# A tail of whole-array, row-half and column-half matmuls after the second FFN, written into four rotating PSUM banks

A Trainium2 kernel in Tile, reviewed for correctness before it was run.

## The reference

~~~python
import math
import jax, jax.numpy as jnp
from jax import lax
import numpy as np
D_MODEL = 1024
BATCH = 1
SEQ = 512
DEPTH = 1
HEAD_DIM = 64
N_HEADS_FOX = 8
N_HEADS_DSA = 8
N_IDX_HEADS = 8
IDX_DIM = 64
TOPK_MAX = 256
Q_BLOCK = 128
N_BUCKETS = 32
MAX_DISTANCE = 128
D_FF = 2816
EPS = 1e-6
NEG_INF = -1e30
FOX_W = N_HEADS_FOX * HEAD_DIM
DSA_W = N_HEADS_DSA * HEAD_DIM
IDX_Q_W = N_IDX_HEADS * IDX_DIM
IN_SPLITS = (FOX_W, FOX_W, FOX_W, N_HEADS_FOX,
             DSA_W, HEAD_DIM, HEAD_DIM,
             IDX_Q_W, IDX_DIM, N_IDX_HEADS,
             D_MODEL, D_MODEL)
IN_WIDTH = 3 * FOX_W + N_HEADS_FOX + DSA_W + 2 * HEAD_DIM + IDX_Q_W + IDX_DIM + N_IDX_HEADS + 2 * D_MODEL
kernel_name = "hybrid_fox_dsa_macaron_gated"
def rms_norm(x, g):
    xf = x.astype(jnp.float32)
    y = xf * lax.rsqrt(jnp.mean(xf * xf, axis=-1, keepdims=True) + EPS)
    return (y * g.astype(jnp.float32)).astype(x.dtype)
def swiglu_ffn(x, g, w_gate, w_up, w_down):
    h = rms_norm(x, g)
    return (jax.nn.silu(h @ w_gate) * (h @ w_up)) @ w_down
def t5_causal_bucket(rel):
    max_exact = N_BUCKETS // 2
    relf = jnp.maximum(rel, 1).astype(jnp.float32)
    large = max_exact + (jnp.log(relf / max_exact) / math.log(MAX_DISTANCE / max_exact)
                         * (N_BUCKETS - max_exact)).astype(jnp.int32)
    large = jnp.minimum(large, N_BUCKETS - 1)
    return jnp.where(rel < max_exact, rel, large)
def split_columns(z):
    outs, off = [], 0
    for w in IN_SPLITS:
        outs.append(z[..., off:off + w])
        off += w
    return outs
def fox_attention(q, k, v, log_f):
    S = q.shape[1]
    cum = jnp.cumsum(log_f, axis=1).transpose(0, 2, 1)
    scale = HEAD_DIM ** -0.5
    outs = []
    for start in range(0, S, Q_BLOCK):
        end = start + Q_BLOCK
        logits = jnp.einsum('bqhd,bkhd->bhqk', q[:, start:end], k[:, :end]).astype(jnp.float32) * scale
        logits = logits + cum[:, :, start:end, None] - cum[:, :, None, :end]
        qpos = jnp.arange(start, end)[:, None]
        kpos = jnp.arange(end)[None, :]
        logits = jnp.where(kpos <= qpos, logits, NEG_INF)
        p = jax.nn.softmax(logits, axis=-1).astype(v.dtype)
        outs.append(jnp.einsum('bhqk,bkhd->bqhd', p, v[:, :end]))
    return jnp.concatenate(outs, axis=1)
def dsa_attention(q, k, v, q_idx, k_idx, w_idx, rel_bias):
    S = q.shape[1]
    topk = min(TOPK_MAX, S // 4)
    scale = HEAD_DIM ** -0.5
    idx_scale = IDX_DIM ** -0.5
    w = w_idx.astype(jnp.float32) * (N_IDX_HEADS ** -0.5)
    gather = jax.vmap(lambda arr, ind: arr[ind])
    outs = []
    for start in range(0, S, Q_BLOCK):
        end = start + Q_BLOCK
        n_keys = min(S, max(end, topk))
        qpos = jnp.arange(start, end)
        kpos = jnp.arange(n_keys)
        causal = kpos[None, :] <= qpos[:, None]
        s_idx = jax.nn.relu(jnp.einsum('bqhd,bkd->bqhk', q_idx[:, start:end],
                                       k_idx[:, :n_keys]).astype(jnp.float32) * idx_scale)
        score = jnp.einsum('bqhk,bqh->bqk', s_idx, w[:, start:end])
        score = jnp.where(causal[None], score, NEG_INF)
        _, sel = lax.top_k(score, topk)
        valid = sel <= qpos[None, :, None]
        k_sel = gather(k, sel)
        v_sel = gather(v, sel)
        logits = jnp.einsum('bqhd,bqkd->bhqk', q[:, start:end], k_sel).astype(jnp.float32) * scale
        bucket = t5_causal_bucket(jnp.maximum(qpos[None, :, None] - sel, 0))
        bias = rel_bias.astype(jnp.float32)[bucket]
        logits = logits + bias.transpose(0, 3, 1, 2)
        logits = jnp.where(valid[:, None], logits, NEG_INF)
        p = jax.nn.softmax(logits, axis=-1).astype(v.dtype)
        outs.append(jnp.einsum('bhqk,bqkd->bqhd', p, v_sel))
    return jnp.concatenate(outs, axis=1)
def setup_inputs(seed: int = 0) -> dict:
    key = jax.random.key(seed)
    ks = jax.random.split(key, 24)
    f32 = jnp.float32
    def dense(k, fan_in, fan_out):
        return jax.random.normal(k, (fan_in, fan_out), f32) * fan_in ** -0.5
    def gain(k, n):
        return 1.0 + 0.02 * jax.random.normal(k, (n,), f32)
    return {
        "x": jax.random.normal(ks[0], (BATCH, SEQ, D_MODEL), f32),
        "ffn1_norm": gain(ks[1], D_MODEL),
        "ffn1_w_gate": dense(ks[2], D_MODEL, D_FF),
        "ffn1_w_up": dense(ks[3], D_MODEL, D_FF),
        "ffn1_w_down": dense(ks[4], D_FF, D_MODEL),
        "mix_norm": gain(ks[5], D_MODEL),
        "w_in": dense(ks[6], D_MODEL, IN_WIDTH),
        "b_forget": 1.0 + 0.1 * jax.random.normal(ks[7], (N_HEADS_FOX,), f32),
        "fox_q_norm": gain(ks[8], HEAD_DIM),
        "fox_k_norm": gain(ks[9], HEAD_DIM),
        "dsa_q_norm": gain(ks[10], HEAD_DIM),
        "dsa_k_norm": gain(ks[11], HEAD_DIM),
        "rel_bias": 0.5 * jax.random.normal(ks[12], (N_BUCKETS, N_HEADS_DSA), f32),
        "w_branch_a": dense(ks[13], FOX_W, D_MODEL),
        "w_branch_b": dense(ks[14], DSA_W, D_MODEL),
        "w_out": dense(ks[15], D_MODEL, D_MODEL),
        "ffn2_norm": gain(ks[16], D_MODEL),
        "ffn2_w_gate": dense(ks[17], D_MODEL, D_FF),
        "ffn2_w_up": dense(ks[18], D_MODEL, D_FF),
        "ffn2_w_down": dense(ks[19], D_FF, D_MODEL),
    }
def reference(x, ffn1_norm, ffn1_w_gate, ffn1_w_up, ffn1_w_down, mix_norm, w_in, b_forget,
              fox_q_norm, fox_k_norm, dsa_q_norm, dsa_k_norm, rel_bias,
              w_branch_a, w_branch_b, w_out, ffn2_norm, ffn2_w_gate, ffn2_w_up, ffn2_w_down):
    B, S, _ = x.shape
    for _layer in range(DEPTH):
        x = x + 0.5 * swiglu_ffn(x, ffn1_norm, ffn1_w_gate, ffn1_w_up, ffn1_w_down)
        h = rms_norm(x, mix_norm)
        (fq, fk, fv, ff, dq, dk, dv, iq, ik, iw, ga, gb) = split_columns(h @ w_in)
        fq = rms_norm(fq.reshape(B, S, N_HEADS_FOX, HEAD_DIM), fox_q_norm)
        fk = rms_norm(fk.reshape(B, S, N_HEADS_FOX, HEAD_DIM), fox_k_norm)
        fv = fv.reshape(B, S, N_HEADS_FOX, HEAD_DIM)
        log_f = jax.nn.log_sigmoid((ff + b_forget).astype(jnp.float32))
        o_a = fox_attention(fq, fk, fv, log_f).reshape(B, S, FOX_W)
        dq = rms_norm(dq.reshape(B, S, N_HEADS_DSA, HEAD_DIM), dsa_q_norm)
        dk = rms_norm(dk, dsa_k_norm)
        iq = iq.reshape(B, S, N_IDX_HEADS, IDX_DIM)
        o_b = dsa_attention(dq, dk, dv, iq, ik, iw, rel_bias).reshape(B, S, DSA_W)
        merged = jax.nn.sigmoid(ga) * (o_a @ w_branch_a) + jax.nn.sigmoid(gb) * (o_b @ w_branch_b)
        x = x + merged @ w_out
        x = x + 0.5 * swiglu_ffn(x, ffn2_norm, ffn2_w_gate, ffn2_w_up, ffn2_w_down)
    return x
_drawn_inputs = setup_inputs
def setup_inputs(seed=0):
    import zlib
    import numpy as np
    out = dict(_drawn_inputs(seed))
    spreads = {}
    factors = {'ffn1_norm': 4.753,
     'mix_norm': 4.041,
     'b_forget': 4.808,
     'fox_q_norm': 8.0,
     'fox_k_norm': 8.0,
     'dsa_q_norm': 8.0,
     'dsa_k_norm': 8.0,
     'ffn2_norm': 7.522,
     'rel_bias': 3.072}
    for name, (base, spread) in spreads.items():
        noise = np.random.default_rng([zlib.crc32(name.encode()), seed]).standard_normal(out[name].shape)
        drawn = base * np.exp(spread * noise) if base else spread * noise
        out[name] = __import__('jax').numpy.asarray(drawn.astype(out[name].dtype))
    for name, factor in factors.items():
        out[name] = (out[name] * factor).astype(out[name].dtype)
    return out
~~~

## The kernel before

This version passed the check below.

Parts that the change does not touch are left out, as marked.

~~~python
from contextlib import ExitStack, nullcontext
from itertools import chain, cycle
import numpy as np
import concourse.bass as bass
import concourse.tile as tile
from concourse import mybir
from concourse.masks import make_identity
from concourse._compat import with_exitstack
F32 = mybir.dt.float32
F32R = mybir.dt.float32r
AF = mybir.ActivationFunctionType
OP = mybir.AluOpType
AX = mybir.AxisListType
PSUM = bass.MemoryType.PSUM
P = 128
T = 512
NT = T // P
D = 1024
KD = D // P
DFF = 2816
KF = DFF // P
FILL = (2.1, 2.3, 2.0, 2.0, 1.7, 1.7, 1.7, 1.7, 2.0, 2.0, 1.4, 1.5, 1.2, 1.2, 1.9, 2.3)
FILL_LAST = 0.8
FILL_IX = 0.5
TOPK_PRE, TOPK_BEAT = 1.3, 1
W_COLS, W_AT = 1088, 8
EARLY_GATES = 4
MM = 0.64
WARM = 7
H = 8
DH = 64
TOPK = 128
EPS = 1e-6
BIG = 1e30
S_W = 208
GA = ("g_ffn1", "g_mix", "g_ffn2")
QUEUES = {
    "PE": """
        0:716 7:3 0:213 7 0:191 7:6 0:42 3:6 0:12 8:5 0:126 8 0:82 4:2 0:176 11:3 0:40 8:2 0:16 3 0:28 8:6 19:3 0:8 11:3
        17:6 0:13 9:2 0 8:2 0:5 3:5 11:5 0:3 8:4 15:7 0:11 4 0 3 9:2 0:6 3 0:23 8:3 0:57 6:2 0:33""",
# ... lines 41 to 63 left out
GROUPS = ((0, 8), (8, 16), (16, 22))
PLAIN = {1: 6, 2: 0}
HT = T // 2
HK = KD // 2
@with_exitstack
def tile_hybrid_layer(ctx: ExitStack, tc: tile.TileContext, a: dict):
    nc = tc.nc
    V, S, G, PE = nc.vector, nc.scalar, nc.gpsimd, nc.tensor
    by_hand = ExitStack()
    by_hand.enter_context(tc.manual_schedule(engines={mybir.EngineType.PE}))
    const = ctx.enter_context(tc.tile_pool(name="const", bufs=1))
    xpool = ctx.enter_context(tc.tile_pool(name="xpool", bufs=1))
    wpool = ctx.enter_context(tc.tile_pool(name="wpool", bufs=3))
    tmp = ctx.enter_context(tc.tile_pool(name="tmp", bufs=6))
    small = ctx.enter_context(tc.tile_pool(name="small", bufs=4))
    psum = ctx.enter_context(tc.tile_pool(name="psum", bufs=1, space=PSUM))
    acc_tags = [cycle(("acc0", "acc1", "acc2"))]
    def acc_tile(name, tag=None):
        return psum.tile([P, T], F32, tag=tag or next(acc_tags[0]), name=name)
    def tmp_tile(name):
        return tmp.tile([P, T], F32, tag="t", name=name)
    ones = const.tile([P, P], F32, name="ones")
    G.memset(ones, 1.0)
    idle = psum.tile([P, T], F32, tag="pt", bufs=2, name="idle")
    for _ in range(WARM):
        PE.matmul(idle[:, 0:P], ones, ones, start=True, stop=True)
    ident = const.tile([P, P], F32, name="ident")
    make_identity(nc, ident)
    trin = const.tile([P, P], F32, name="trin")
# ... lines 93 to 95 left out
    cpos = const.tile([P, P], F32, name="cpos")
# ... lines 97 to 99 left out
    nhalf = const.tile([P, 8], F32, name="nhalf")
    G.memset(nhalf, -0.5)
    gains = const.tile([P, 3, KD], F32, name="gains")
    x = [const.tile([P, T], F32, name=f"x{d}") for d in range(KD)]
    hg = const.tile([P, 4], F32, name="hg")
    bf = const.tile([P, H], F32, name="bf")
    xh, xl = [None] * KD, [None] * KD
    def stream(i, dtype, name):
        return xpool.tile([P, 2 * T], dtype, tag=f"X{i}", name=name)
    ssq = [None]
    lo_eng, added, hold = [V], [], [None]
    first = None
    raw_tags = cycle(("ra", "rb", "rc"))
    def raw_tile(tag):
        return wpool.tile([P, 1024], F32, tag=tag, bufs=1, name=tag)
    def split_w(raw, f=1024, at=0):
        wh, wl = (wpool.tile([P, W_COLS], F32R, tag=nm, name=nm)[:, at:at + 1024] for nm in ("wh", "wl"))
# ... lines 117 to 120 left out
    def load_w(src, n, m, raw=None, at=0, by_dma=False):
        f = n * m
        if raw is None:
            raw = raw_tile(next(raw_tags))
        wh, wl = (wpool.tile([P, W_COLS], F32R, tag=nm, name=nm)[:, at:at + 1024] for nm in ("wh", "wl"))
        with tc.high_priority(offset=1 if first else 30):
# ... lines 127 to 135 left out
    def mm3(out, lh, ll, rh, rl, start, stop, **more):
        PE.matmul(out, lh, rh, start=start, stop=False, **more)
        PE.matmul(out, lh, rl, start=False, stop=False, **more)
        PE.matmul(out, ll, rh, start=False, stop=stop, **more)
    def queue_up(traced):
        ends = {i.engine: i for i in traced}
        for name, runs in QUEUES.items():
# ... lines 143 to 147 left out
            for i, after in zip(queue[1:], queue):
                tc.add_manual_dep(i, after.name, mybir.DependencyInfo(
# ... lines 150 to 164 left out
    def square(d):
        sq = tmp.tile([P, T], F32, tag="ssq", bufs=1, name="ssq") if d == 0 else tmp_tile("sq")
# ... lines 167 to 174 left out
    def norm_stats():
        ps = psum.tile([P, T], F32, tag="pt", bufs=2, name="ps_ssq")
        for t in range(NT):
            PE.matmul(ps[:, t:t + 1], ssq[0][:, t * P:(t + 1) * P], ones[:, 0:1], start=True, stop=True)
        v = small.tile([P, NT], F32, tag="v", name="v")
        V.tensor_scalar(v, ps[:, 0:NT], 1.0 / D, EPS, op0=OP.mult, op1=OP.add)
        r = small.tile([P, NT], F32, tag="rstd", bufs=2, name="rstd")
        G.tensor_tensor(r, v, nhalf[:, 0:NT], op=OP.pow)
        yield r
        pb = psum.tile([P, T], F32, tag="pt", bufs=2, name="ps_rb")
        for t in range(NT):
            PE.transpose(pb[:, t * P:(t + 1) * P], r[:, t:t + 1].to_broadcast([P, P]), ident)
        rb = tmp.tile([P, T], F32, tag="rb", bufs=1, name="rb")
        V.tensor_copy(rb, pb)
# ... lines 189 to 201 left out
    def merge_in(d, ps, neg, lows, parts):
        k, g = d % HK, gains[:, 2, d:d + 1]
        lo, hi = slice(0, HT), slice(HT, T)
        cast = done = None
        def behind(ins):
# ... lines 207 to 212 left out
        if d < HK:
# ... lines 214 to 220 left out
            return None
        (xn, ta), tb = lows[k], tmp_tile("tb")
        V.tensor_add(x[d][:, hi], ps[:, hi], x[d][:, hi])
        first = V.scalar_tensor_tensor(tb[:, lo], x[d][:, hi], neg, ta[:, lo], op0=OP.mult, op1=OP.subtract)
        with behind(first):
            V.tensor_add(x[d][:, lo], ps[:, lo], x[d][:, lo])
        h, l = parts["tb"]
        cast = S.copy(h[:, lo], tb[:, lo])
        V.scalar_tensor_tensor(ta[:, hi], x[d][:, hi], g, xn[:, hi], op0=OP.mult, op1=OP.subtract)
        done = V.tensor_sub(l[:, lo], tb[:, lo], h[:, lo].bitcast(F32))
        with behind(done):
            V.scalar_tensor_tensor(tb[:, hi], x[d][:, lo], neg, tb[:, lo], op0=OP.mult, op1=OP.subtract)
        split_to(parts["ta"], ta, done)
        split_to([z[:, hi] for z in parts["tb"]], tb[:, hi], done)
        scaled(*parts["b2"], slice(0, T))
        with behind(cast):
            sq = square(d)
# ... lines 238 to 240 left out
    def halves(pool):
        pool.tile([P, 8], F32, name="pad")
        return {nm: [pool.tile([P, HK * cols], F32R, name=nm + i).rearrange("p (k t) -> p k t", k=HK) for i in "hl"]
                for nm, cols in (("b1", HT), ("tb", T), ("ta", T), ("b2", T))}
    def ffn(n, nxt, parts=lambda d: [slice(0, T)], ops=None, behind=None):
        wg, wu, wp, wd = (a.get(f"w_{nm}{n}") for nm in ("gate", "up", "pair", "down"))
        merged = ops is not None
        plains = PLAIN[n]
        with ExitStack() as ffn_ctx:
            ap = ffn_ctx.enter_context(tc.tile_pool(name=f"ffn{n}", bufs=1))
            act = {}
            if merged:
                ap.tile([P, 56], F32, name="pad")
            else:
                ops = halves(ffn_ctx.enter_context(tc.tile_pool(name=f"halves{n}", bufs=1)))
            def part(nm, k):
                return [t[:, k] for t in ops[nm]]
            def act_tiles(f):
                q, lo = f // 2, next(lo for lo, hi in GROUPS if lo <= f < hi)
                j = q - lo // 2
                if q not in act:
                    act[q] = ([ap.tile([P, 2 * T], F32R, tag=f"a{j}{i}", name=f"a{i}") for i in "hl"]
# ... lines 263 to 280 left out
            def combine(k):
                xn = ap.tile([P, 2 * T], F32, tag="rd", name="xn")
# ... lines 283 to 286 left out
                yield
                ta, tb = tmp_tile("ta"), tmp_tile("tb")
                V.tensor_sub(ta[:, :HT], lo[:, :HT], lo[:, HT:])
                V.scalar_tensor_tensor(tb[:, :HT], ta[:, :HT], -1.0, hi[:, HT:], op0=OP.mult, op1=OP.subtract)
                V.tensor_sub(ta[:, HT:], hi[:, HT:], lo[:, HT:])
                V.scalar_tensor_tensor(tb[:, HT:], tb[:, :HT], -1.0, hi[:, :HT], op0=OP.mult, op1=OP.subtract)
                split_to(part("tb", k), tb)
                yield
                split_to(part("ta", k), ta)
                split_to(part("b2", k), hi)
                yield
            def moving(nm, half):
                sl = slice(half * HT, half * HT + HT)
                return [t if nm == "b1" else t[:, :, sl] for t in ops[nm]]
            combos = None if merged else chain(*(combine(k) for k in range(HK)))
            held, pair0, rbs = [], [], []
            stats = norm_stats()
            mid = {5: lambda: next(stats), 7: lambda: held.append(next(stats))}
            class Step:
                ahead = 3
# ... lines 307 to 315 left out
            def run_gate(f):
                def run(w):
                    spare = psum.tile([P, T], F32, tag="s", bufs=2, name="pg2") if (n, f) == (1, 2) else None
                    pg[0] = fm_product(w, "pg", ps=spare)
                return run
            def run_up(f):
                def run(w):
                    if f == 1:
                        pu = fm_product(w, "pu", mid, psum.tile([P, T], F32, tag="s", bufs=2, name="pu1"))
# ... lines 325 to 333 left out
            def pair_steps(q, last):
# ... lines 335 to 349 left out
                def gu_tile():
                    return stream(2 + next(gu_at), F32, "gu").rearrange("p (m t) -> p m t", m=2)
                def split_a():
                    t["s1"] = stream(0, F32, "s1")
# ... lines 354 to 373 left out
                def run_a(w):
                    t["A"] = acc_tile("pA")
                    product(t["A"], w, moving("b1", 0), True)
                    t["c1"] = tmp_tile("c1")
                    S.copy(t["c1"], t["A"])
                def run_s2(w):
                    t["B"] = acc_tile("pB")
                    product(t["B"], w, moving("tb", 0), True)
                    if merged and q == 0:
                        next(stats)
                    t["u2"] = tmp_tile("u2")
                    V.tensor_add(t["u2"], t["B"], t["c1"])
                def run_s1(w):
                    t["C"] = acc_tile("pC")
                    product(t["C"], w, moving("ta", 0), True)
                def run_s3(w):
                    product(t["B"], w, moving("ta", 1), False)
                    if merged and q == 0:
                        held.append(next(stats))
                        rbs.append(ap.tile([P, T], F32, name="rbh"))
                        S.mul(rbs[0], held[0], 0.5)
# ... lines 395 to 401 left out
                def run_d(w):
                    product(t["B"], w, moving("tb", 1), False)
                    V.scalar_tensor_tensor(t["gu2"][:, :, :HT], view(t["B"]), -1.0, view(t["c1"]), op0=OP.mult, op1=OP.subtract)
                    finish(2 * q + 1, t["gu2"])
# ... lines 406 to 417 left out
            def run_down(d, lo, hi, open_downs):
# ... lines 419 to 433 left out
                def run(w):
                    if d < 2:
                        ps = acc_tile("pd")
                        products(w, ps, order[:-2], slice(0, T))
                        open_downs.append((d, w, ps))
                        if d == 1:
                            for e, w, ps in open_downs:
                                products(w, ps, order[-2:], slice(0, T))
                                update(e, ps, slice(0, T))
                        return
                    for cols in parts(d) if end else [slice(0, T)]:
                        ps = acc_tile("pd")[:, cols]
                        products(w, ps, order, cols)
                        update(d, ps, cols)
                return run
            steps = []
            gu_at = cycle(range(4))
            for lo, hi in GROUPS:
                for f in range(lo, min(hi, plains)):
# ... lines 453 to 459 left out
            if first:
                pg[0], pu = acc_tile("pg"), acc_tile("pu")
                for ks in ((0, 1), (2, 3), (4, 5), (6, 7)):
                    for k in ks:
                        for ps, w in zip((pg[0], pu), first):
                            PE.matmul(ps, w[k][0], xh[k], start=k == 0, stop=False)
                        for ps, w in zip((pg[0], pu), first):
                            PE.matmul(ps, w[k][1], xh[k], start=False, stop=False)
                    for k in ks:
                        for ps, w in zip((pg[0], pu), first):
                            PE.matmul(ps, w[k][0], xl[k], start=False, stop=k == KD - 1)
                pair0.extend((pg[0], pu))
            queue = [(i, ld) for i, st in enumerate(steps) for ld in st.loads]
            ws, used = {}, [*(next(raw_tags) for _ in range(3)), "rd", "re"] if merged else []
            def load():
                i, (key, f, src) = queue.pop(0)
# ... lines 476 to 478 left out
                t = ap.tile([P, 1024], F32, tag=tag, name=tag) if tag in ("rd", "re") else raw_tile(tag)
# ... lines 480 to 499 left out
            for i, st in enumerate(steps):
# ... lines 501 to 503 left out
                if rbs and combos:
                    for _ in range(2):
                        if next(combos, "end") == "end":
                            combos = None
                            free.add("rd")
                            break
    first = [[], []]
    with tc.tile_pool(name="begin", bufs=1) as bp, tc.manual_schedule(
            engines={mybir.EngineType.SP, mybir.EngineType.Activation, mybir.EngineType.DVE}):
        raws = {}
        def fetch(src, lo, hi, eng=nc.sync):
            raws[src, lo] = raw = bp.tile([P, 1024], F32, name=f"{src}{lo}")[:, :(hi - lo) * P]
# ... lines 516 to 518 left out
        def split_both(lo):
            for src in ("w_gate1", "w_up1"):
                parts = [bp.tile(list(raws[src, lo].shape), F32R, name=f"{src}{lo}{i}") for i in "hl"]
# ... lines 522 to 542 left out
        both, prepped = {lo: split_both(lo) for lo in (0, 2, 4)}, [prep(d, 0) for d in range(KD)]
        next(both[0])
        next(prepped[0])
        next(both[0])
        next(prepped[1])
        for d in (0, 1):
            next(prepped[d], 0)
        for lo, ds in ((2, (2, 3)), (4, (4, 5, 6, 7))):
            for _ in range(2):
                next(both[lo])
            for d in ds:
                for _ in range(2):
                    next(prepped[d], 0)
        add_square(0)
    nc.sync.dma_start(hg, a["hgain"])
    nc.sync.dma_start(bf, a["bforget"])
    gq = const.tile([P, 2], F32, name="gq")
    ffn(1, lambda d, cols: (list(prep(d, 1)), add_square(d)))
    with ExitStack() as merge_ctx, ExitStack() as mix_ctx, ExitStack() as att_ctx:
        mp = mix_ctx.enter_context(tc.tile_pool(name="mix", bufs=1))
        at = att_ctx.enter_context(tc.tile_pool(name="att", bufs=1))
# ... lines 564 to 569 left out
        sg = at.tile([P, NT, S_W - 128], F32, name="sg")
        sd = [at.tile([P, NT, 2, DH], F32, tag="cb", bufs=2, name="sd") for _ in range(2)]
        dkh = at.tile([P, T], F32R, name="dkh")
        dkl = at.tile([P, T], F32R, name="dkl")
        dvv = at.tile([P, NT, P], F32R, name="dvv")
        cum = at.tile([P, NT, H], F32, name="cum")
        ncum = at.tile([P, NT, H], F32, name="ncum")
        dram = att_ctx.enter_context(tc.tile_pool(name="dram", bufs=1, space=bass.MemoryType.DRAM))
        cum_rows = dram.tile([H, T], F32, name="cum_rows")
        wi = at.tile([P, NT, H], F32, name="wi")
        sc = [None] + [at.tile([P, P * (i + 1)], F32, name=f"sc{i}") for i in range(1, NT)]
# ... lines 581 to 586 left out
        def qk_scale(src, nh):
            sq = mp.tile([P, T], F32, tag="sqh", bufs=2, name="sqh")
            S.activation(sq[:, :nh * DH], src, AF.Square)
            ss = small.tile([P, 8], F32, tag="ss", name="ss")
            V.tensor_reduce(ss[:, :nh], sq[:, :nh * DH].rearrange("p (h d) -> p h d", d=DH), axis=AX.X, op=OP.add)
            ins = V.tensor_scalar(ss[:, :nh], ss[:, :nh], 1.0 / DH, EPS, op0=OP.mult, op1=OP.add)
            mark(ins, 3.5)
            r = small.tile([P, 8], F32, tag="rh", name="rh")
            G.tensor_tensor(r[:, :nh], ss[:, :nh], nhalf[:, :nh], op=OP.pow)
            return r
        def transposed(cols, name, tag=None):
            ps = acc_tile(name, tag) if tag else psum.tile([P, T], F32, tag="pt", bufs=2, name=name)
            for t in range(NT):
                PE.transpose(ps[:, t * P:(t + 1) * P], cols(t), ident)
            return ps
        def stack_split(ps, nm):
            out = []
            for hf in range(2):
                own, oth = sides(hf)
                st = at.tile([P, T], F32R, tag=nm[hf], bufs=2, name="st")
# ... lines 607 to 610 left out
        def sides(hf):
            return slice(hf * DH, hf * DH + DH), slice(DH - hf * DH, P - hf * DH)
        def split_own(ps, g, own, hi, lo):
            S.mul(hi, ps[own], g[own])
            mark(V.scalar_tensor_tensor(lo, ps[own], g[own], hi.bitcast(F32), op0=OP.mult, op1=OP.subtract), 1.0)
        def stack_mm(out, st, k, i, n):
            b = slice(i * P, (i + 1) * P)
            PE.matmul(out[:, :n], st[:, b], k[0][:, :n], start=True, stop=False)
            PE.matmul(out[:, :n], st[:, b], k[1][:, :n], start=False, stop=True)
        def fm_proj(w, moving, kn, done):
            def run():
# ... lines 622 to 655 left out
        def small_done(ps):
            nonlocal rt
            rt = next(norm)
            for t in range(NT):
                p = ps[t // 2][:, t % 2]
                S.mul(sd[1][:, t], p[:, None, DH:2 * DH].to_broadcast([P, 2, DH]), rt[:, t:t + 1])
                S.mul(sg[:, t], p[:, 128:S_W], rt[:, t:t + 1])
                S.mul(sd[0][:, t], p[:, None, 0:DH].to_broadcast([P, 2, DH]), rt[:, t:t + 1])
                V.tensor_scalar(wi[:, t], sg[:, t, 72:80], rt[:, t:t + 1], DH ** -0.5 * H ** -0.5,
                                op0=OP.mult, op1=OP.mult)
        def iq_done(ps):
            iq.extend(stack_split(ps, ("qh", "ql") if len(iq) < 4 else ("ph", "pl")))
        def normed(key):
            def done(ps):
                out = []
                for b in range(2):
                    kn = mp.tile([P, T], F32, tag="tn", bufs=8, name="kn")
# ... lines 673 to 675 left out
                    r = qk_scale(kn, H)
                    kh = kn.rearrange("p (h d) -> p h d", d=DH)
                    G.tensor_mul(kh, kh, r[:, :, None].to_broadcast([P, H, DH]))
                    out.append(kv)
                tn[key] = out
            return done
        def values(hf):
            def done(ps):
                for t in range(NT):
                    vt = mp.tile([P, 4, P], F32R, tag=f"r{2 * t + hf}", name="fv")
                    src = ps[t // 2][:, t % 2].rearrange("p (h d) -> p h d", d=DH)
                    S.mul(vt[:, :, 0:DH], src, rt[:, t:t + 1])
                    mark(V.scalar_tensor_tensor(vt[:, :, DH:P], src, rt[:, t:t + 1], vt[:, :, 0:DH].bitcast(F32),
                                                op0=OP.mult, op1=OP.subtract), 1.5)
                    fv[t, hf] = vt
            return done
        def keep_branch(ps):
            t = mp.tile([P, T], F32, tag=f"r{len(pA)}", name="pA")
            S.copy(t, ps)
            pA.append(t)
        def keep_gate(ps):
            g = mp.tile([P, T], F32, tag="tn", bufs=8, name="ga")
            V.tensor_mul(g, ps, rb)
            ga.append(g)
        def keep_gate_b(ps):
            g = mp.tile([P, T], F32, tag="kh" if len(gb) < 3 else "kl", bufs=3, name="gb")
            V.tensor_mul(g, ps, rb)
            gb.append(g)
        def tm256(name, n, done):
            return tm_proj([weight(a[name][n][:, 4 * c:4 * c + 4], 4, 256, W_AT, True) for c in range(2)], 256, done)
        oA = ([mp.tile([P, T], F32R, tag=f"oh{c}", name="oAh") for c in range(4)],
              [mp.tile([P, T], F32R, tag=f"ol{c}", name="oAl") for c in range(4)])
# ... lines 708 to 717 left out
        class Products:
            def __init__(self):
                self.at, self.gen, self.debt, self.total = 0, None, 0.0, 0.0
            def step(self):
                while self.at < len(units):
                    if self.gen is None:
                        self.gen = units[self.at]()
                    us = next(self.gen, None)
                    if us is not None:
                        self.total += us
# ... lines 728 to 742 left out
        prod.finish(2)
        rb = next(norm)
        ikh = mp.tile([P, T], F32R, tag="kh", bufs=3, name="ikh")
        ikl = mp.tile([P, T], F32R, tag="kl", bufs=3, name="ikl")
# ... lines 747 to 758 left out
        def forget():
            z = small.tile([P, NT, H], F32, tag="z", bufs=1, name="z")
            V.tensor_add(z, sg[:, :, 64:72], bf[:, None, :].to_broadcast([P, NT, H]))
            na = small.tile([P, NT, H], F32, tag="na", bufs=1, name="na")
            V.scalar_tensor_tensor(na, z, -1.0, z, op0=OP.mult, op1=OP.min)
            e = small.tile([P, NT, H], F32, tag="e", bufs=1, name="e")
            S.activation(e, na, AF.Exp)
            u1 = small.tile([P, NT, H], F32, tag="u1", bufs=1, name="u1")
            V.tensor_scalar(u1, e, 1.0, None, op0=OP.add)
            ln = small.tile([P, NT, H], F32, tag="ln", bufs=1, name="ln")
            S.activation(ln, u1, AF.Ln)
            cr = small.tile([P, NT, H], F32, tag="cr", bufs=1, name="cr")
# ... lines 771 to 775 left out
            lf = small.tile([P, NT, H], F32, tag="lf", bufs=1, name="lf")
            V.scalar_tensor_tensor(lf, z, 0.0, ln, op0=OP.min, op1=OP.subtract)
            yield
            pc = psum.tile([P, T], F32, tag="s", bufs=2, name="pc")
            for t in range(NT):
                for j in range(t + 1):
                    PE.matmul(pc[:, t * H:(t + 1) * H], trin if j == t else ones, lf[:, j], start=(j == 0), stop=(j == t))
            V.tensor_copy(cum, pc[:, :NT * H].rearrange("p (t h) -> p t h", t=NT))
            mark(V.tensor_scalar(ncum, cum, -1.0, None, op0=OP.mult), 0.5)
            yield
            ps = psum.tile([P, T], F32, tag="s", bufs=2, name="ps_ct")
            for t in range(NT):
                PE.transpose(ps[0:H, t * P:(t + 1) * P], cum[:, t], ident)
            cum_t = mp.tile([P, T], F32, tag="sqh", bufs=2, name="cum_t")[0:H]
            S.copy(cum_t, ps[0:H])
            S.dma_start(cum_rows, cum_t)
        def topk_steps():
            for r in range(TOPK // 8):
                for i in range(1, NT):
                    m8 = small.tile([P, 8], F32, tag="m8", bufs=6, name="m8")
# ... lines 796 to 805 left out
        def topk_run(n):
# ... lines 807 to 810 left out
            with nullcontext():
                while topk_debt >= 1:
                    next(topk, 0)
                    topk_debt -= 1
        for h in range(H):
# ... lines 816 to 818 left out
            for i in range(1, NT):
                n = P * (i + 1)
                prod.run(FILL_IX)
                ps = psum.tile([P, T], F32, tag="s" if (h * 3 + i) % 2 else "pt", bufs=2, name="ps_ix")
# ... lines 823 to 832 left out
        for g in later:
            next(g)
        def softmax_block(g, i, q, k, bias, pr, st):
            n = P * (i + 1)
            b = bias(i)
            ps = psum.tile([P, T], F32, tag="s", bufs=2, name="ps_qk")
            stack_mm(ps, q[g % 2], k[g % 2], i, n)
            p = at.tile([P, n], F32, tag=f"p{i}", bufs=2, name="p")
# ... lines 841 to 847 left out
        def flip(j, pr):
            pt = psum.tile([P, T], F32, tag="pt", bufs=2, name="pt")
            for i in range(j, NT):
                PE.transpose(pt[:, i * P:(i + 1) * P], pr[i][:, j * P:(j + 1) * P], ident)
            ph = at.tile([P, T], F32R, tag="ph", bufs=2, name="ph")
            pl = at.tile([P, T], F32R, tag="pl", bufs=2, name="pl")
            sl = slice(j * P, T)
            S.copy(ph[:, sl], pt[:, sl])
            V.tensor_sub(pl[:, sl], pt[:, sl], ph[:, sl].bitcast(F32))
            return ph, pl
        def weigh(po, j, vv, ph, pl):
            sl = slice(j * P, T)
            PE.matmul(po[:, sl], vv, ph[:, sl], start=(j == 0), stop=False)
            PE.matmul(po[:, sl], vv, pl[:, sl], start=False, stop=(j == NT - 1))
        def head_out(gg, po, o2):
            h = gg % H
            own, oth = sides(h % 2)
            if h % 2 == 0:
                pair_o[0] = at.tile([P, T], F32, tag="o", bufs=2, name="o")
            o = pair_o[0]
            S.copy(o[own], po[oth])
            if gg < 6:
                o3 = mp.tile([P, T], F32, tag="o3", bufs=2, name="o3")
# ... lines 871 to 879 left out
        def get_q(g):
# ... lines 881 to 884 left out
            out = [at.tile([P, T], F32R, tag=tag, bufs=2, name="st") for tag in ("qh", "ql")]
# ... lines 886 to 889 left out
        def get_k(g):
# ... lines 891 to 895 left out
            for hf in range(2):
                own, oth = sides(hf)
                k = [mp.tile([P, T], F32R, tag=tag, bufs=3, name=tag) for tag in ("kh", "kl")]
# ... lines 899 to 903 left out
        def get_bias(g):
            cb = at.tile([P, T], F32, tag="cb", bufs=2, name="cb")
# ... lines 906 to 919 left out
        plan = [(16.3, lambda: ahead.update(k=get_k(0))),
                (17.2, lambda: [next(g, 0) for g in later]),
                (18.8, lambda: next(later[1], 0)),
                (23.4, lambda: ahead.update(q=get_q(0))),
                (23.6, lambda: ahead.update(b=get_bias(0)))]
# ... lines 925 to 936 left out
        def value_step(g, j):
            nonlocal flipped, po, oB
            new = (g, j, *flip(j, probs[g])) if g < 2 * H else None
            if flipped:
                fg, fj, ph, pl = flipped
                if fj == 0:
                    po = psum.tile([P, T], F32, tag="acc2" if fg > H and fg % 2 else "pv", name="po")
# ... lines 944 to 949 left out
                if fj == NT - 1:
                    if fg == H:
                        prod.finish(n_fox + EARLY_GATES + KD)
                        oB = ([mp.tile([P, T], F32R, tag=f"oh{c}", name="oBh") for c in range(4)],
                              [mp.tile([P, T], F32R, tag=f"ol{c}", name="oBl") for c in range(4)])
# ... lines 955 to 958 left out
        for g in range(2 * H):
            lo_eng[0] = G if g < 2 else V
            if g == H:
                acc_tags[0] = cycle(("acc0", "acc1"))
            q, k, bias = nq, nk, nb
            probs[g] = [None] * NT
            st = [small.tile([P, NT], F32, tag=nm, name=nm) for nm in ("mn", "rs")]
            for s in range(NT):
                vg, vj = (g - 1, s - 1) if s else (g - 2, NT - 1)
                if vg >= 0:
                    value_step(vg, vj)
                topk_run(TOPK_BEAT)
                softmax_block(g, NT - 1 - s, q, k, bias, probs[g], st)
                prod.run(FILL[g], limit(g, s))
                topk_run(TOPK_BEAT)
                if g == H - 1 and s == NT - 1:
                    for _ in topk:
                        pass
                if g + 1 < 2 * H:
                    if s == 0:
                        nb = get_bias(g + 1)
                    if s == (g > H) and g % 2:
                        nq = get_q(g + 1)
                    if s == 1 and g % 2:
                        nk = get_k(g + 1)
        for g, j in ((14, 3), (15, 0), (15, 1), (15, 2), (15, 3), (16, 0)):
            value_step(g, j)
            prod.run(FILL_LAST)
        prod.finish(len(units))
        acc_tags[0] = cycle(("acc0", "acc1", "acc2"))
        ends = queue_up(nc.cur_bb.bb.instructions[start:])
        ctx.enter_context(tc.manual_schedule(engines={mybir.EngineType.PE}))
        att_ctx.close()
        with tc.tile_pool(name="late", bufs=1, side="right") as lp:
            mh, ml = [], []
            for d in range(4, KD):
                w = load_w(a["w_gb"][d], KD, P)
                with tc.issue_after(ends[mybir.EngineType.PE]):
                    ps = fm_product(w, "ps_gb")
                g = (mp.tile([P, T], F32, tag="kl", bufs=3, name="gb") if d < 6 else
                     lp.tile([P, T], F32, name=f"gb{d}"))
                V.tensor_mul(g, ps, rb)
                gb.append(g)
            for d in range(KD):
                sa = lp.tile([P, T], F32, tag="sa", bufs=2, name="sa")
                with tc.issue_after(ends[mybir.EngineType.Activation]):
                    S.activation(sa, ga[d], AF.Sigmoid)
                V.tensor_mul(pA[d], pA[d], sa)
            for d in range(KD):
                wh, wl = load_w(a["w_bb"][d], 4, P)
                ps = acc_tile("ps_bb")
                for k in range(4):
                    mm3(ps, wh[:, k], wl[:, k], oB[0][k], oB[1][k], k == 0, k == 3)
                with tc.issue_after(ends[mybir.EngineType.Activation]):
                    S.activation(gb[d], gb[d], AF.Sigmoid)
                m = tmp_tile("m")
                V.tensor_mul(m, ps, gb[d])
                V.tensor_add(m, m, pA[d])
                mh.append(lp.tile([P, T], F32R, name=f"mh{d}"))
                ml.append(lp.tile([P, T], F32R, name=f"ml{d}"))
                S.copy(mh[d], m)
                V.tensor_sub(ml[d], m, mh[d].bitcast(F32))
            mix_ctx.close()
            ops = halves(merge_ctx.enter_context(tc.tile_pool(name="halves2", bufs=1)))
            gneg = lp.tile([P, KD], F32, name="gneg")
            V.tensor_scalar(gneg, gains[:, 2], -1.0, None, op0=OP.mult)
            lows, last = {}, None
            for d in [k + o for k in range(HK) for o in (0, HK)]:
                wh, wl = load_w(a["w_out"][d], KD, P)
                ps = acc_tile("ps_out")
                for k in range(KD):
                    mm3(ps, wh[:, k], wl[:, k], mh[k], ml[k], k == 0, k == KD - 1)
                last = merge_in(d, ps, gneg[:, d:d + 1], lows, {nm: [z[:, d % HK] for z in ops[nm]] for nm in ops})
            lp.tile([P, 24], F32, name="pad")
        ffn(2, lambda d, cols: nc.sync.dma_start(a["y"][:, d, cols], x[d][:, cols]),
            lambda d: [slice(0, T)] if d < KD - 1 else [slice(0, T // 2), slice(T // 2, T)], ops, last)
def _fm(w):
    k, n = w.shape
    return w.reshape(k // P, P, n // P, P).transpose(2, 1, 0, 3)
def _tm(w):
    k, n = w.shape
    return w.reshape(k // P, P, n).transpose(1, 0, 2)
def _tm256(w):
    k, n = w.shape
    return w.reshape(k // P, P, n // 256, 256).transpose(2, 1, 0, 3)
def _bucket(rel):
    rel = np.asarray(rel)
    me = 16
    relf = np.maximum(rel, 1).astype(np.float32)
    large = me + (np.log(relf / np.float32(me)) / np.float32(np.log(8.0)) * np.float32(16)).astype(np.int32)
    return np.where(rel < me, rel, np.minimum(large, 31))
def _layout(x, ffn1_norm, ffn1_w_gate, ffn1_w_up, ffn1_w_down, mix_norm, w_in, b_forget,
            fox_q_norm, fox_k_norm, dsa_q_norm, dsa_k_norm, rel_bias,
            w_branch_a, w_branch_b, w_out, ffn2_norm, ffn2_w_gate, ffn2_w_up, ffn2_w_down):
    o = {}
    o["x"] = x.reshape(T, KD, P).transpose(2, 1, 0)
    o["gains"] = np.stack([g.reshape(KD, P).T for g in (ffn1_norm, mix_norm, ffn2_norm)], axis=1)
    o["hgain"] = np.stack([np.concatenate([g, g]) for g in (fox_q_norm, dsa_q_norm, fox_k_norm, dsa_k_norm)], axis=1)
    o["bforget"] = np.broadcast_to(b_forget, (P, H))
    for n, (g, u, dn) in ((1, (ffn1_w_gate, ffn1_w_up, ffn1_w_down)), (2, (ffn2_w_gate, ffn2_w_up, ffn2_w_down))):
        if PLAIN[n]:
            o[f"w_gate{n}"] = _fm(g)[:PLAIN[n]]
            o[f"w_up{n}"] = _fm(u)[:PLAIN[n]]
        gu = np.stack([_fm(w)[PLAIN[n]:].reshape(-1, 2, P, 2, HK, P) for w in (g, u)])
        o[f"w_pair{n}"] = gu.transpose(1, 2, 4, 3, 0, 5, 6).reshape(-1, 4, P, 2 * HK * P)
        o[f"w_down{n}"] = _fm(dn)
    c = lambda lo, hi: w_in[:, lo:hi]
    o["w_s"] = _tm(np.concatenate([c(2056, 2120), c(2696, 2760), c(2120, 2184), c(1536, 1544), c(2760, 2768)], axis=1))
    o["w_fq"] = _tm256(c(0, 512))
    o["w_fk"] = _tm256(c(512, 1024))
    o["w_fv"] = _tm256(c(1024, 1536))
    o["w_dq"] = _tm256(c(1544, 2056))
    o["w_iq"] = _fm(c(2184, 2696))
    o["w_ga"] = _fm(c(2768, 3792))
    o["w_gb"] = _fm(c(3792, 4816))
    o["w_ba"] = _fm(w_branch_a)
    o["w_bb"] = _fm(w_branch_b)
    o["w_out"] = _fm(w_out)
    dist = np.maximum(384 + np.arange(P)[:, None] - np.arange(T)[None, :], 0)
    o["rel"] = rel_bias[_bucket(dist)].transpose(2, 0, 1)
    return {k: np.ascontiguousarray(v) for k, v in o.items()}
def kernel(**inputs):
    import concourse.bacc as bacc
    from concourse.bass_utils import run_bass_kernel_spmd
    inp = {k: np.asarray(v) for k, v in inputs.items()}
    lay = _layout(**inp)
    nc = bacc.Bacc("TRN2", target_bir_lowering=False, num_devices=1, dynamic_dma_scratch_size=2048)
    arrays, aps = {}, {}
    for name, arr in lay.items():
        arrays[f"in_{name}_dram"] = arr
        aps[name] = nc.dram_tensor(f"in_{name}_dram", arr.shape, mybir.dt.from_np(arr.dtype), kind="ExternalInput").ap()
    aps["y"] = nc.dram_tensor("out_0_dram", (P, KD, T), F32, kind="ExternalOutput").ap()
    with tile.TileContext(nc, schedule_with_timeline_sim=True) as tc:
        tile_hybrid_layer(tc, aps)
    r = run_bass_kernel_spmd(nc, [arrays], core_ids=[0])
    y = r.results[0]["out_0_dram"]
    return np.ascontiguousarray(y.transpose(2, 1, 0)).reshape(1, T, D)
~~~

## The change

After the second FFN has issued its output DMAs, the kernel runs a short fixed sequence of extra matmuls on TensorE. They use the full array, then 64-row halves, then 64-column halves, in F32R and in plain F32. The operands come from an FFN operand tile that is still resident, and the results rotate over the four banks of tags "s" and "pt". Nothing reads these results, so `y` should be computed exactly as before.

~~~diff
--- before.py
+++ after.py
@@ -1031,8 +1031,31 @@
                 last = merge_in(d, ps, gneg[:, d:d + 1], lows, {nm: [z[:, d % HK] for z in ops[nm]] for nm in ops})
             lp.tile([P, 24], F32, name="pad")
         ffn(2, lambda d, cols: nc.sync.dma_start(a["y"][:, d, cols], x[d][:, cols]),
             lambda d: [slice(0, T)] if d < KD - 1 else [slice(0, T // 2), slice(T // 2, T)], ops, last)
+        banks = [psum.tile([P, T], F32, tag=tag, bufs=2, name="after") for tag in ("s", "s", "pt", "pt")]
+        turn = cycle(banks)
+        low, high = slice(0, DH), slice(DH, P)
+        rounded = ops["tb"][0][:, 0]
+        exact = rounded.bitcast(F32)
+        def whole(z, n):
+            PE.matmul(next(turn)[:, :n], z[:, :P], z[:, :n], start=True, stop=True)
+        def row_halves(z, n):
+            PE.matmul(next(turn)[:, :n], z[low, :P], z[low, :n], start=True, stop=True)
+            PE.matmul(next(turn)[:, :n], z[high, :P], z[high, :n], start=True, stop=True)
+        def column_halves(z, n):
+            PE.matmul(next(turn)[low, :n], z[:, low], z[:, :n], start=True, stop=True)
+            PE.matmul(next(turn)[high, :n], z[:, high], z[:, :n], start=True, stop=True)
+        whole(rounded, T)
+        for _ in range(2):
+            row_halves(rounded, T)
+        whole(rounded, T)
+        row_halves(rounded, T)
+        whole(exact, P)
+        row_halves(exact, P)
+        whole(exact, P)
+        column_halves(exact, P)
+        whole(rounded, T)
 def _fm(w):
     k, n = w.shape
     return w.reshape(k // P, P, n // P, P).transpose(2, 1, 0, 3)
 def _tm(w):
~~~

## The check

The check is the build for the chip, then a run in the instruction-level simulator with its race detector on. The run must end, and the outputs must be finite and agree with the reference within bounds. The ways it can end:

A. it passes
B. a data race: two accesses to the same memory (SBUF, PSUM or DRAM) that nothing orders, a PSUM bank conflict among them
C. a semaphore race: a wait that different increments can meet, or an increment or clear that is not ordered with a wait and can change what the wait sees
D. deadlock or hang: instructions wait on each other for ever, whether the build finds the cycle, the simulator stops, or the run times out
E. NaN or inf turns up in an output or on the way
F. wrong values: finite, but they differ from the reference by more than the check allows
G. a read of memory that was never written or still holds another tile's data, or an access out of bounds
H. the build refuses the kernel: no space, an operand or instruction that the hardware rules do not allow, or a check of the builder such as low-precision accumulation
I. the chip stops the program with an error

## The review, before the run

**PSUM space.** The pool holds acc0, acc1 and acc2 (one bank each), "pv" (one), "s" (two) and "pt" (two), which is eight banks. The new line asks for two "s" and two "pt" tiles with the same `bufs=2` and the same [P, T] F32 shape, so the pool does not grow. In FFN 2, `PLAIN[2]` is 0, so the visible "s" uses `pg2` and `pu1` do not occur. "pt" is used by `ps_ssq` and `ps_rb`, which are read long before the tail. Only two tiles per tag are live, so no third slot is awaited.

**Bank order.** Numbering the banks 0 to 3, the sequence is:
- whole 0
- row halves 1, 2
- row halves 3, 0
- whole 1
- row halves 2, 3
- whole F32 0
- row halves F32 1, 2
- whole F32 3
- column halves 0, 1
- whole 2

The danger is two different row tiles writing one bank at once, which the Trainium skill's PSUM page lists as a collision. The adjacent row halves use 1, 2, 3, 0, all distinct. Bank 2 goes from a high half to a low half, but whole 1 lies between them and needs every row. Bank 3 goes from low to high across the same whole matmul. Bank 2 goes from low to high again across whole F32 0. Bank 0's first whole write comes before the high half that reuses it, and the two share rows 64–127. The column halves go to different banks and different partitions. PE is under `manual_schedule`, so trace order is issue order, and matmuls complete in that order.

**Operand lifetime.** `rounded = ops["tb"][0][:, 0]` belongs to pool "halves2" in `merge_ctx`. The new code is indented inside that `with`, so the pool is still open. `ffn(2, ...)` receives `ops` and takes its pair-product operands from it through `moving`. Its own tiles come from another pool, and no visible line reuses the halves' tags.

**Initialisation.** For d = 4, k = 0, `cast = S.copy(h[:, lo], tb[:, lo])` writes columns 0–255. `split_to([z[:, hi] for z in parts["tb"]], tb[:, hi], done)` covers 256–511. All 512 columns and 128 partitions are written, and RAW tracking orders these writes before PE's reads.

**Written bits and values.** Every new matmul has `start=True, stop=True`, so nothing accumulates on old contents. No engine reads the banks afterwards, so the partial column writes cannot expose unwritten bytes. The initial `WARM` matmuls into `idle` are also unread. The operands are finite, so the products are finite too.

**Shapes.** A whole product is [128,128] by [128,n] into [128,n]. Row halves contract 64 rows into 128 partitions. Column halves give [64,128] at output partition 0 or 64. n is 512 or 128, within one bank. The half starts, 0 and 64, are legal tile positions.

**Dtypes.** The F32R data has F32R producers. `exact` is the `bitcast(F32)` view already used elsewhere, and both operands of each matmul agree. Column halves use only `exact`, so no F32R output starts at partition 64. The skill's PSUM page says float32r matmuls force the full column group.

**Scheduling and semaphores.** `queue_up` takes its slice of instructions before the late stage, so its counts do not change. The tail is last on PE and no output DMA depends on it. There are no hand-written semaphores. PE waits only on operands and released slots, so no cycle forms.

**Least trusted place.** `PE.matmul(next(turn)[:, :n], z[high, :P], z[high, :n], ...)` with F32R and no explicit tile position. The builder must derive row position 64 from the operands and accept a half-row F32R matmul. The F32 column half at `[high, :n]` needs the same derivation. The visible code has no precedent for either. A second doubt is whether the race detector credits the intervening whole matmul as ordering the row tiles.

A 0.80, B 0.06, C 0.01, D 0.02, E 0.005, F 0.015, G 0.02, H 0.06, I 0.01.

Forecast: A.

## The result

The version failed with a data race.

~~~text
PsumBankConflict: PSUM bank conflict (core 0): PE WRITE(after_11572) and the earlier PE WRITE(after_11572) both use PSUM bank 0, partitions 0-31, and nothing orders them: the earlier instruction is PE instruction #6850 and engine PE is only synchronized with PE instructions through #6793. PSUM collision: two Tensor Engine matmuls from different row tiles (stationary operands at SBUF partitions 64 and 0, tiling mode 64x128) write the same PSUM bank quadrant (partitions 0-127 and 0-127) without ordering. The PE array runs different row tiles of one tiling mode concurrently; on trn2 this is NRT error 1004 (PSUM_COLLISION) at 4 or more fp32 columns per matmul and silently wrong sums at 1-2 columns. Order the two with a semaphore wait, or put them on different banks. (neuron-cc's scheduler fences such pairs, in a pass concourse does not run; Tile serializes the accesses to each PSUM bank.)
Prior Instruction I-11576 :  PE Matmult out=[dt.float32@after_11572_set:[[512, 128], [1, 512]]] in=[dt.float32r@tbh_7760_set+131072:[[2048, 64], [1, 512]], dt.float32r@tbh_7760_set+131072:[[2048, 64], [1, 128]]] start_tensor_calc=True stop_tensor_calc=True tile_size=(64, 128) tile_position=(64, 0) 
Current Instruction I-11580 :  PE Matmult out=[dt.float32@after_11572_set:[[512, 128], [1, 512]]] in=[dt.float32r@tbh_7760_set:[[2048, 64], [1, 512]], dt.float32r@tbh_7760_set:[[2048, 64], [1, 128]]] start_tensor_calc=True stop_tensor_calc=True tile_size=(64, 128) tile_position=(0, 0) 
~~~

## The repair

A later version passed the same check. Against the failing version:

~~~diff
--- before.py
+++ after.py
@@ -1027,30 +1027,29 @@
                 wh, wl = load_w(a["w_out"][d], KD, P)
                 ps = acc_tile("ps_out")
                 for k in range(KD):
                     mm3(ps, wh[:, k], wl[:, k], mh[k], ml[k], k == 0, k == KD - 1)
                 last = merge_in(d, ps, gneg[:, d:d + 1], lows, {nm: [z[:, d % HK] for z in ops[nm]] for nm in ops})
             lp.tile([P, 24], F32, name="pad")
         ffn(2, lambda d, cols: nc.sync.dma_start(a["y"][:, d, cols], x[d][:, cols]),
             lambda d: [slice(0, T)] if d < KD - 1 else [slice(0, T // 2), slice(T // 2, T)], ops, last)
         banks = [psum.tile([P, T], F32, tag=tag, bufs=2, name="after") for tag in ("s", "s", "pt", "pt")]
-        turn = cycle(banks)
         low, high = slice(0, DH), slice(DH, P)
         rounded = ops["tb"][0][:, 0]
         exact = rounded.bitcast(F32)
         def whole(z, n):
-            PE.matmul(next(turn)[:, :n], z[:, :P], z[:, :n], start=True, stop=True)
+            PE.matmul(banks[2][:, :n], z[:, :P], z[:, :n], start=True, stop=True)
         def row_halves(z, n):
-            PE.matmul(next(turn)[:, :n], z[low, :P], z[low, :n], start=True, stop=True)
-            PE.matmul(next(turn)[:, :n], z[high, :P], z[high, :n], start=True, stop=True)
+            PE.matmul(banks[0][:, :n], z[low, :P], z[low, :n], start=True, stop=True)
+            PE.matmul(banks[1][:, :n], z[high, :P], z[high, :n], start=True, stop=True)
         def column_halves(z, n):
-            PE.matmul(next(turn)[low, :n], z[:, low], z[:, :n], start=True, stop=True)
-            PE.matmul(next(turn)[high, :n], z[:, high], z[:, :n], start=True, stop=True)
+            PE.matmul(banks[3][low, :n], z[:, low], z[:, :n], start=True, stop=True)
+            PE.matmul(banks[3][high, :n], z[:, high], z[:, :n], start=True, stop=True)
         whole(rounded, T)
         for _ in range(2):
             row_halves(rounded, T)
         whole(rounded, T)
         row_halves(rounded, T)
         whole(exact, P)
         row_halves(exact, P)
         whole(exact, P)
         column_halves(exact, P)
~~~

## Which parts matter

Each of these was run through the same check:

- only the part of the repair at lines 1041 to 1047 (from `PE.matmul(next(turn)[:, :n], z[:, :P], z[:, :n], start=True, stop=True`) of the failing version: passed the check

## Why

The fault is the shared rotation `turn = cycle(banks)` together with the two lines of `row_halves`, each of which takes `next(turn)`. Nothing ties a row half to a bank, so over the tail the low and high halves fall into the same banks.

Number the four entries of `banks` 0 to 3 and count the writes in call order:

1. whole, entry 0
2. low half, entry 1
3. high half, entry 2
4. low half, entry 3
5. high half, entry 0
6. whole, entry 1
7. low half, entry 2
8. high half, entry 3

While pairs follow each other, a rotation of four returns each half to entries of the same parity. The single `whole(rounded, T)` at write 6 shifts that parity. Write 7 is therefore a low half in entry 2, which write 3 filled from a high half.

The message fits this count. The prior instruction I-11576 has `tile_position=(64, 0)` and the current one, I-11580, has `tile_position=(0, 0)`. Both have `tile_size=(64, 128)`, 512 columns and the same output `after_11572`. Their numbers differ by four, as writes 3 and 7 do. "PSUM bank 0" in the message is the physical bank, not entry 0 of the list.

The earlier instruction is PE #6850, and PE was "only synchronized with PE instructions through #6793". So no wait covers it. The full-array matmul at write 6 goes to another bank and counts as no ordering for the detector. Neither does the order of the PE queue.

Two earlier reuses were not reported: write 5 after write 1 (high half after whole) and write 6 after write 2 (whole after low half). That agrees with the message, which objects to "different row tiles of one tiling mode". By the same count, writes 4 and 8 in entry 3 would be another such pair, and so would write 7 and the F32 high half (write 11) in entry 2. The message names only the first pair met.

The repair gives each role its own bank. Low halves always write `banks[0]`, high halves `banks[1]`, whole products `banks[2]` and column halves `banks[3]`. Two row tiles of the 64x128 mode then never write one bank, however the calls are arranged. This removes the conflicting accesses themselves and hides nothing from the checker. The two column halves share `banks[3]` on disjoint partitions. The Trainium skill's PSUM page quotes the vendor's guide as allowing different column tiles in one bank at the same time, and the repaired version passed.

The run of lines 1041 to 1047 alone passed, so those three function bodies suffice. The only other part of the repair deletes `turn = cycle(banks)`, which those lines leave unused. It has no share in the cure.

Within the three bodies the runs do not separate the lines. The message points only at `row_halves`, so pinning its two lines to `banks[0]` and `banks[1]` is probably enough, with the other two left on the rotation (not run). A wait between write 3 and write 7 is the message's other suggestion (not run). By the count above, the other two pairs would need ordering too.

The evidence does not settle why no wait was emitted although the message says "Tile serializes the accesses to each PSUM bank". It does not show whether the manual schedule of PE has anything to do with it.

## On a chip

Possibly: the Trainium skill's PSUM page records that two TensorE writes from different row tiles of one tiling mode into one bank and quadrant raise error 1004 at four or more columns, and these write 512. Nothing shown says whether these two would overlap in time on a chip with three matmuls between them, one of them over the full array. Nothing visible reads the banks after the tail, so the harm to expect is the error status and not a wrong `y`.

## The review in hindsight

The review worked out the bank rotation correctly and even listed the failing pair. The step that went wrong is "Bank 2 goes from a high half to a low half, but whole 1 lies between them and needs every row." It took a full-array matmul in another bank as an ordering between two row tiles, and the detector does not count it as one.

Its support, "matmuls complete in that order", does not close the gap: finishing in order does not mean that two matmuls never run at once. The code shows the pair before any run, and no hand-written wait or dependency between the two writes. Whether Tile would emit a wait for them cannot be read off these lines, and the review cited no such wait, only queue order on PE.

The review did raise "whether the race detector credits the intervening whole matmul as ordering the row tiles". It left that as a second doubt and gave B 0.06.

The first doubt at its least trusted place, that the builder might not derive the positions or accept the halves, was not borne out. The message shows `tile_position=(64, 0)` on an F32R half although the code gives no position. The line quoted there is also the one that issued the earlier write of the failing pair. Its reading of space, initialisation and dtypes met no objection in the runs.

## What to carry to other kernels

When matmuls of less than 128 rows share rotating PSUM banks, list (bank, row tile, tiling mode) for every write and look for one bank written by two row tiles of the same mode. Queue order and a full-array matmul into another bank did not count as ordering between them here. A rotation that looks disjoint within each pair can break when an odd number of other writes shifts it. Giving each row tile its own bank removed this conflict; reads and writes of those banks by other engines still need their own ordering.
